# A change to a kernel

A Trainium2 kernel in raw Bass. Each change is traced through the code before it is run; then its result is given, and at the end why.

## The inputs

From the reference program:

~~~python
D_MODEL = 1024
BATCH = 1
SEQ = 512
DEPTH = 1
EPS = 1e-6
A_GROUPS = 8
A_GROUP_DIM = D_MODEL // A_GROUPS
A_WIDTH = A_GROUPS * A_GROUP_DIM
CHUNK = 128
B_HEADS = 8
B_HEAD_DIM = D_MODEL // 16
B_V_DIM = 2 * B_HEAD_DIM
QK_WIDTH = B_HEADS * 2 * B_HEAD_DIM
B_WIDTH = B_HEADS * B_V_DIM
Q_BLOCK = 128
IN_COLS = 2 * A_WIDTH + 2 * QK_WIDTH + B_WIDTH
N_GROUPS = 4
EXPERTS_PER_GROUP = 8
N_EXPERTS = N_GROUPS * EXPERTS_PER_GROUP
TOP_K = 2
D_EXPERT = D_MODEL // 4
MOE_BLOCK = 128
CHUNK_2 = 64
SB_BLOCK = 128
DN_HEADS = 4
DN_DK = 128
DN_DV = 128
DN_CONV = 4
SB_HEADS = 8
SB_DH = 64
DN_WIDTH = DN_HEADS * DN_DV
SB_WIDTH = SB_HEADS * SB_DH
N_BRANCH = 2
A_QKV1 = 2 * DN_HEADS * DN_DK + DN_WIDTH
A_Z1 = A_QKV1 + DN_WIDTH
A_B1 = A_Z1 + DN_HEADS
A_A1 = A_B1 + DN_HEADS
B_QKV1 = A_A1 + 3 * SB_WIDTH
B_Z1 = B_QKV1 + SB_WIDTH
G1 = B_Z1 + N_BRANCH * D_MODEL
PROJ_WIDTH = G1
_drawn_inputs = setup_inputs
def setup_inputs(seed=0):
    out = dict(first_inputs(seed))
    for name, value in second_inputs(seed + 1).items():
        if name != "x":
            out[name + "_2"] = value
    return out
def setup_inputs(seed=0):
    import zlib
    import numpy as np
    out = dict(_drawn_inputs(seed))
    spreads = {}
    factors = {'v_norm_g': 3.841,
     'b_s': 3.051,
     'q_norm_g': 4.395,
     'k_norm_g': 2.943,
     'lambda_k1': 5.281,
     'lambda_q2': 5.657,
     'sub_norm_g': 4.047,
     'b_gate': 3.865,
     'b_rg': 6.009,
     'b_re': 4.889,
     'norm_gain_2': 5.877,
     'b_gate_2': 8.0,
     'dn_out_gain_2': 8.0,
     'sb_q_gain_2': 8.0,
     'sb_k_gain_2': 8.0}
    for name, (base, spread) in spreads.items():
        noise = np.random.default_rng([zlib.crc32(name.encode()), seed]).standard_normal(out[name].shape)
        drawn = base * np.exp(spread * noise) if base else spread * noise
        out[name] = __import__('jax').numpy.asarray(drawn.astype(out[name].dtype))
    for name, factor in factors.items():
        out[name] = (out[name] * factor).astype(out[name].dtype)
    return out
~~~

## The kernel

This version passes the check below. Parts that the changes do not touch are left out, as marked.

~~~python
import collections
from contextlib import ExitStack
import concourse.bass as bass
import concourse.mybir as mybir
F32 = mybir.dt.float32
F32R = mybir.dt.float32r
I32 = mybir.dt.int32
U32 = mybir.dt.uint32
ALU = mybir.AluOpType
ACT = mybir.ActivationFunctionType
AX_X = mybir.AxisListType.X
MUL, ADD, SUB, MAX, MIN = ALU.mult, ALU.add, ALU.subtract, ALU.max, ALU.min
P = 128
BANKS = 8
BANK = 512
EPS = 1e-6
NEG = -1.0e30
class Signal:
    def __init__(self, sem, step=1):
        self.sem, self.step, self.count, self.at, self.counting = sem, step, 0, {}, True
    def mark(self, *event):
        self.count += self.step
        if event:
            assert self.counting or self.at[event] >= self.count, event
            if self.counting:
                self.at[event] = self.count
        return self.sem, self.step
    def also(self, *event):
        if self.counting:
            self.at[event] = self.count
    def now(self):
        return self.sem, self.count
    def __getitem__(self, event):
        event = event if isinstance(event, tuple) else (event,)
        return self.sem, self.at.get(event, 0) if self.counting else self.at[event]
# ... lines 36 to 38 left out
    def wait_ge(self, sem, value):
        if value > self.past.get(sem.name, 0):
            self.past[sem.name] = value
            self.e.wait_ge(sem, value)
class Counting:
    def matmul(self, *a, **k):
        return self
    transpose = activation = preload_act_table_set = matmul
    tensor_tensor = tensor_scalar = scalar_tensor_tensor = tensor_copy = tensor_reduce = reciprocal = matmul
    memset = affine_select = iota = dma_start = indirect_dma_start = wait_ge = then_inc = If = matmul
# ... lines 49 to 54 left out
class Banks:
    def __init__(self):
        self.of = {}
        self.begin()
    def begin(self):
        self.full, self.inside, self.before = collections.deque(range(BANKS)), [None] * BANKS, {}
    def take(self, key):
        b = self.full.popleft()
        self.before[key], self.inside[b], self.of[key] = self.inside[b], key, b
    def filled(self, key):
        self.full.append(self.of[key])
def build(nc, x, norm1_g, w_in, v_norm_g, w_s, b_s, q_norm_g, k_norm_g, lambda_q1, lambda_k1,
# ... lines 67 to 70 left out
    sem = lambda name: ctx.enter_context(nc.semaphore(name))
    sb = lambda name, shape, dt=F32: ctx.enter_context(nc.sbuf_tensor(name, shape, dt))
    SEQ, D = x.shape[1], x.shape[2]
    NT = SEQ // P
    KD = D // P
    HB = 4
    UNIT = 2048
# ... lines 78 to 81 left out
    NG, NE = w_rg.shape[2], w_re.shape[2]
# ... lines 83 to 85 left out
    CAP = 64
    EXTRA = (SEQ * TOPK) // (CAP + 1)
    PAIRS = NE // 2
# ... lines 89 to 91 left out
    SBH, SBD = 8, sb_q_gain_2.shape[1]
    TAPS = conv_w_2.shape[1]
    LEAD = TAPS - 1
    LEVELS = 6
    NB = 2 * DH
    N16 = NT * DH
    NH = DH * DK
    xn_dram = nc.dram_tensor("xn_scratch", [SEQ, D], F32, kind="Internal").ap()
    gate_dram = nc.dram_tensor("gate_scratch", [KD, P, SEQ], F32, kind="Internal").ap()
    x2_dram = nc.dram_tensor("x2_scratch", [SEQ, D], F32, kind="Internal").ap()
    NR, NS = 3, 2
    raw = sb("raw", [P, NR, UNIT])
    with nc.sbuf_tensor("w_plain", [P, 2 * NS, UNIT], F32) as w_plain:
        pass
    whi = sb("whi", [P, NS, UNIT], F32R)
    wlo = sb("wlo", [P, NS, UNIT], F32R)
    with nc.sbuf_tensor("h_plain", [P, 4, UNIT], F32) as h_plain:
        pass
    hthi = sb("hthi", [P, KD, SEQ], F32R)
    htlo = sb("htlo", [P, KD, SEQ], F32R)
    with nc.sbuf_tensor("y_plain", [P, 2, KD, SEQ], F32) as y_plain:
        pass
    yhi = sb("yhi", [P, KD, SEQ], F32R)
    ylo = sb("ylo", [P, KD, SEQ], F32R)
    m_all = sb("merged", [P, KD * SEQ])
    W = sb("work", [P, 4, UNIT])
    T = sb("scratch", [P, 5632])
    C = sb("consts", [P, 1536])
    SM = sb("smalls", [P, 2360])
    SI = sb("small_ints", [P, 192], I32)
    SX = sb("extra_tiles", [P, NE], I32)
    wba_r = sb("wba_r", [P, 2, KD * 2 * DH], F32R)
    vrows = sb("vector_rows", [P, P])
    idx = sb("slot_tokens", [P, COLS], U32)
    PS = ctx.enter_context(nc.psum_tensor("PS", [P, BANKS, BANK], F32))
    def bc(ap, shape):
        return ap.unsqueeze(len(ap.shape)).broadcast_to(shape)
    def as_f32(ap):
        return ap.bitcast(F32)
    def tiles(ap):
        return ap.rearrange("p (i n) -> p i n", i=NT)
    def heads(ap):
# ... lines 134 to 140 left out
    def piece(whole, at, limit, shape):
# ... lines 142 to 144 left out
        a = whole[:, at[0]:at[0] + n]
        at[0] += n
        assert at[0] <= limit, at
# ... lines 148 to 152 left out
    ident, ones, upper, vcols = const(P), const(P), const(P), const(P)
    level = [const(P) for _ in range(LEVELS)]
# ... lines 155 to 157 left out
    def column(name, ap, n):
        at = v_at[0]
# ... lines 160 to 162 left out
    for name, ap, n in (
# ... lines 164 to 170 left out
        at = column(name, ap, n)
        column_loads.append((vrows[at:at + n, :], ap))
    for name, g in (("q1", q_norm_g), ("k1", k_norm_g), ("q2", sb_q_gain_2), ("k2", sb_k_gain_2)):
        at = column(name, g, 1)
# ... lines 175 to 177 left out
    g1, gv, bg, g2, g3, bg2 = (columns[n] for n in ("g1", "gv", "bg", "g2", "g3", "bg2"))
# ... lines 179 to 314 left out
    pe, ve, ac, po = (Signal(sem(f"{n}_done")) for n in ("tensor", "vector", "scalar", "pool"))
# ... lines 316 to 329 left out
    bank = Banks()
    def inside(*key):
        return PS[:, bank.of[key] if not pe.counting else 0, :]
    def emptied(key):
        done = ("out", *(key or ()))
        return ve[done] if done in ve.at else ac[done] if done in ac.at else (pe.sem, 0)
# ... lines 336 to 380 left out
    NAT = tiles(W[:, 0:3, :].rearrange("p a n -> p (a n)"))
    UB = T[:, 1024:1024 + 2 * (SEQ + 4)].rearrange("p (u n) -> p u n", u=2)
    SGB = T[:, 2560:2560 + 2 * SEQ].rearrange("p (u n) -> p u n", u=2)
    CV = W[:, 3, :].rearrange("p (c n) -> p c n", c=HB)
    bat = T[0:NB, 3584:3584 + SEQ]
    ZA = m_all[:, 0:UNIT].rearrange("p (c n) -> p c n", c=HB)
    ZB = m_all[:, UNIT:2 * UNIT].rearrange("p (c n) -> p c n", c=HB)
    places = [T[:, n * BANK:(n + 1) * BANK] for n in range(11)]
# ... lines 389 to 396 left out
    beside_nat = {"qb": raw[:, 1, :], "kb": raw[:, 2, :]}
    PAUSE = 5
    spread = lambda a, i: bc(by_tile(a, i), [P, DH, DK])
    each = lambda a: a.unsqueeze(1).broadcast_to([P, DH, P])
    O = NAT[:, :, 2 * NH:3 * NH]
    sq_out = T[:, 0:UNIT]
    tmp2 = T[:, UNIT:UNIT + 2 * BANK].rearrange("p (u n) -> p u n", u=2)
    SQ2 = T[:, 0:UNIT]
# ... lines 405 to 419 stand in the diff
        def fresh(*key):
            bank.take(key)
            on.wait_ge(*emptied(bank.before[key]))
            return PS[:, bank.of[key], :]
        def turn(o, i):
            n = i.shape[0]
            return e.transpose(o, i, ident[0:n, 0:n])
# ... lines 427 to 430 left out
        def normalise_by_tile(tag):
            on.wait_ge(*po["ident"])
            for k in range(KD):
                bank.take((tag, k))
            for i in range(NT):
                on.wait_ge(*(ve[tag, "xs", i] if i < NT - 1 else ac[tag, "xs", i]))
                for k in range(KD):
                    if i == 0:
                        on.wait_ge(*emptied(bank.before[tag, k]))
                    m = turn(PS[:, bank.of[tag, k], i * P:i * P + P], xs[:, i, k * P:k * P + P])
# ... lines 441 to 451 left out
        def router(i):
            of = slice(i * (NG + NE), (i + 1) * (NG + NE))
# ... lines 454 to 463 left out
        def part(name, b, kh, turned, hi, lo, ready=None, by_k=None):
# ... lines 465 to 467 left out
            for c in range(HB):
# ... lines 469 to 472 left out
                for k in range(HB):
# ... lines 474 to 477 left out
                    if kh == 0 and k == 0:
                        on.wait_ge(*emptied(bank.before[key]))
# ... lines 480 to 495 left out
        def product(name, b, turned, hi, lo, ready=None, by_k=None, first=0):
# ... lines 497 to 499 left out
        def natural_in_steps(name, b, ready):
# ... lines 501 to 503 left out
            for c0 in range(0, HB, 2):
                for c in (c0, c0 + 1):
                    bank.take((name, b, c))
                for kh in range(n):
                    for c in (c0, c0 + 1):
                        cols, key = slice(c * P, c * P + P), (name, b, c)
                        wh, wl = parts[kh]
                        for k in range(HB):
# ... lines 512 to 514 left out
                            if kk == 0:
                                on.wait_ge(*emptied(bank.before[key]))
# ... lines 517 to 526 left out
        on.wait_ge(*po["ident"])
        ps = fresh("vectors")
        e.transpose(ps[:, 0:P], vrows[:, :], ident).then_inc(*pe.mark("vectors"))
# ... lines 530 to 532 left out
        for b in range(2):
            product("va", b, False, hthi, htlo, by_k=lambda k: ve["out", "n1", k])
            if b == 0:
                on.wait_ge(*po["spatial"])
# ... lines 537 to 653 left out
        ps = fresh("biases")
# ... lines 655 to 658 left out
        for _ in part("wo", 1, 0, False, hthi, htlo, by_k=merged):
# ... lines 660 to 673 left out
        ps = fresh("rank")
# ... lines 675 to 677 left out
        e.matmul(rp, upper, both5, start=True, stop=False, skip_group_check=True)
# ... lines 679 to 683 left out
        ps = fresh("info")
# ... lines 685 to 689 left out
        ps = fresh("info weights")
# ... lines 691 to 703 left out
        def up(m, a):
# ... lines 705 to 711 left out
            for k in range(KD):
                for x in range(2):
                    rows_ = slice(x * CAP, x * CAP + CAP)
# ... lines 715 to 726 left out
        def down(m):
            u, j = m % 2, unit["down", m][0]
            w = [raw_place(j + x).rearrange("p (k n) -> p k n", k=2) for x in range(2)]
            for half in range(2):
# ... lines 731 to 735 left out
                for k in range(2):
                    for x in range(2):
                        rows_ = slice(x * CAP, x * CAP + CAP)
# ... lines 739 to 802 left out
        ps = fresh("ba")
# ... lines 804 to 808 left out
        ps = fresh("dta")
# ... lines 810 to 812 left out
        for _ in part("za", 0, 0, True, hthi, htlo, h_ready):
            pass
        ps = fresh("bat")
# ... lines 816 to 821 left out
        for _ in part("za", 0, 1, True, hthi, htlo, h_ready):
            pass
        ps = fresh("sums")
# ... lines 825 to 836 left out
        for _ in part("zb", 0, 0, True, hthi, htlo, h_ready):
# ... lines 838 to 863 left out
        def delta_tile(i):
            kT_, kbT, _, qdT, _, dec, MT, TI, TT, qkT, nwT, GR = sets[i % 2]
# ... lines 866 to 896 left out
            for c in range(2):
                R = slice(64 * c, 64 * c + 64)
# ... lines 899 to 917 left out
                m.then_inc(*pe.mark(("qS", c), i))
# ... lines 919 to 939 left out
        for n, _ in enumerate(part("zb", 0, 1, True, hthi, htlo, h_ready)):
# ... lines 941 to 949 left out
        for _ in beside:
# ... lines 951 to 959 left out
        def product_around(name, b, hi, lo, ready, early):
            j0, n = unit[name, b]
            for c in range(HB):
                bank.take((name, b, c))
            for kh in range(2):
                j = j0 + kh
                wh, wl = halves(j)
                for c in range(HB):
# ... lines 968 to 970 left out
                    if kh == 0:
                        on.wait_ge(*emptied(bank.before[key]))
                    for k in range(HB):
                        kk, cols = kh * HB + k, slice(c * P, c * P + P)
                        m = passes(PS[:, bank.of[key], :], hi[:, kk, cols], lo[:, kk, cols], wh[:, k, :],
                                   wl[:, k, :], kk == 0, kk == KD - 1)
                    if kh:
                        m.then_inc(*pe.mark(*key))
                        bank.filled(key)
                    elif c == HB - 1:
                        m.then_inc(*pe.mark("unit", j))
                if kh == 0:
                    early()
            pe.also("unit", j)
# ... lines 985 to 1042 stand in the diff
            product("u2a", b, True, yhi[:, 0:4, :], ylo[:, 0:4, :], by_k=lambda k: ve["ya2", k])
        for b in range(2):
            product("g2b", b, True, hthi, htlo, h_ready)
        for b in range(2):
            product("u2b", b, True, yhi[:, 4:8, :], ylo[:, 4:8, :], by_k=lambda k: ve["yb2", k])
        for b in range(2):
            product("out", b, False, hthi, htlo, by_k=lambda k: ve["merged2", k])
    def vector(e):
        on = Waits(e)
        tt, ts, stt = e.tensor_tensor, e.tensor_scalar, e.scalar_tensor_tensor
        t_at[0] = TEMPORARIES
        next_unit = [0]
        def settle():
            on.wait_ge(*ve.now())
        def red(o, a, op, neg=False):
            return e.tensor_reduce(o, a, AX_X, op, negate=neg)
        def split():
            j = next_unit[0]
            next_unit[0] += 1
            hi, lo = split_place(j)
            on.wait_ge(*ac["hi", j])
            tt(lo, raw_place(j), as_f32(hi), SUB).then_inc(*ve.mark("lo", j))
        def mean_square(tag, n, count):
            ts(rms_tmp[:, 0:n], stat[tag][0], 1.0 / count, EPS, MUL, ADD).then_inc(*ve.mark("mean", tag))
# ... lines 1067 to 1069 left out
        def inverse_root(tag, n):
            v, _, y, h = (rms_tmp[:, i * 32:i * 32 + n] for i in range(4))
            r = stat[tag][1]
            on.wait_ge(*ac["root", tag])
            stt(h, y, -0.5, y, MUL, MUL).then_inc(*ve.mark())
# ... lines 1075 to 1077 left out
            stt(r, h, 1.5, y, ADD, MUL).then_inc(*ve.mark())
            return r
        def normalise(tag, gains, before=()):
# ... lines 1081 to 1085 left out
            for i in range(NT - 1):
                ts(xs[:, i, :], s[:, i, :], r[:, i:i + 1], None, MUL).then_inc(*ve.mark(tag, "xs", i))
# ... lines 1088 to 1090 left out
            for k in range(KD):
                on.wait_ge(*ac["hi", tag, k])
# ... lines 1093 to 1110 left out
        on.wait_ge(*ac["ba hi"])
        tt(wbal, wba, as_f32(wbah), SUB).then_inc(*ve.mark("ba split"))
        for b in range(2):
# ... lines 1114 to 1126 left out
            for g in range(4):
# ... lines 1128 to 1133 left out
                stt(tiles(tmp), tiles(inside("z", gg)), gv[:, gg:gg + 1],
                    bsb[:, gg * P:gg * P + P].unsqueeze(1).broadcast_to([P, NT, P]), MUL, ADD).then_inc(
# ... lines 1136 to 1139 left out
                on.wait_ge(*ac["ya hi", gg])
                tt(ylo[:, gg, :], tmp, as_f32(yhi[:, gg, :]), SUB).then_inc(*ve.mark("ya", gg))
# ... lines 1142 to 1151 left out
        ts(lam3[0:1, :], lam3[0:1, :], -LAM_INIT, None, ADD).then_inc(*ve.mark("lam"))
        def gains_and_distances():
            on.wait_ge(*pe["nlam"])
            e.tensor_copy(nlam, inside("nlam")[:, 0:1]).then_inc(*ve.mark("out", "nlam"))
            ts(sg8, sg, 1.0 - LAM_INIT, None, MUL).then_inc(*ve.mark())
            for n, a in (("q1", gq8["q1"]), ("q2", gq8["q2"])):
                ts(a, columns[n], HD ** -0.5, None, MUL).then_inc(*ve.mark("gains"))
            on.wait_ge(*po["iota"])
# ... lines 1160 to 1434 left out
        for n in range(2):
            of = slice(n * NT, (n + 1) * NT)
# ... lines 1437 to 1575 left out
        for n in range(2):
            part, tag = NAT[:, :, n * NH:(n + 1) * NH], f"len{n}"
# ... lines 1578 to 1616 left out
        def delta_tile(i):
            kT_, kbT, _, qdT, _, dec, MT, TI, TT, qkT, nwT, GR = sets[i % 2]
# ... lines 1619 to 1635 left out
            for l in range(1, LEVELS):
                if l < LEVELS - 1:
                    on.wait_ge(*pe[("Q", l), i])
                    tt(BT, MT, each(level[l + 1]), MUL).then_inc(*ve.mark("BT", i, l + 1))
# ... lines 1640 to 1657 left out
            for c in range(2):
                R = slice(64 * c, 64 * c + 64)
                on.wait_ge(*pe[("wS", c), i])
                if c:
                    on.wait_ge(*pe[("qS", 0), i])
                elif i:
                    on.wait_ge(*pe[("qS", 1), i - 1])
                settle()
                tt(vn[R], u_[R], heads(inside(("wS", c), i))[R], ADD).then_inc(*ve.mark("out", ("wS", c), i))
# ... lines 1667 to 1669 left out
                on.wait_ge(*pe[("qS", c), i])
# ... lines 1671 to 1688 left out
        def beside_steps():
            for name in ("qb", "kb"):
# ... lines 1691 to 1706 left out
                tt(d, d, bc(r, [P, 32, SBD]), MUL).then_inc(*ve.mark(name, 0, "normed"))
# ... lines 1708 to 1727 left out
        for _ in beside:
# ... lines 1729 to 1739 left out
        for h in range(DH):
# ... lines 1741 to 1743 left out
            stt(tmp2[:, h % 2, :], inside("ya2", h), dng, ZA[:, h, :], MUL, MUL).then_inc(*ve.mark("out", "ya2", h))
            on.wait_ge(*ac["ya2 hi", h])
            tt(ylo[:, h, :], tmp2[:, h % 2, :], as_f32(yhi[:, h, :]), SUB).then_inc(*ve.mark("ya2", h))
        ve.also("delta out")
        split()
        on.wait_ge(*pe["turned", "kb", 0, HB - 1])
# ... lines 1750 to 1781 stand in the diff
            split()
        for b in range(2):
            split()
            for c in range(HB):
                k = b * HB + c
                on.wait_ge(*pe["u2a", b, c])
                on.wait_ge(*ac["out", "g2a", 1, HB - 1])
# ... lines 1789 to 1794 left out
        for b in range(2):
            for _ in range(2):
                if next_unit[0] < UNITS:
                    split()
            for c in range(HB):
                cols = slice(b * BANK, b * BANK + BANK)
# ... lines 1801 to 1804 left out
    def scalar(e):
        on = Waits(e)
        next_unit, table = [0], [None]
        def settle():
            on.wait_ge(*ac.now())
# ... lines 1810 to 1814 left out
        def act(o, i, f, bias=0.0, scale=1.0, accum_out=None):
            need = {ACT.Exp: LOGS, ACT.Ln: LOGS, ACT.Sigmoid: "sigmoid_and_others"}.get(f)
            if need:
                use(need)
            if accum_out is None:
                return e.activation(o, i, f, bias=bias, scale=scale)
            return e.activation(o, i, f, bias=bias, scale=scale, accum_out=accum_out)
        def split():
            j = next_unit[0]
            next_unit[0] += 1
            hi, _ = split_place(j)
            on.wait_ge(*raw_got[raw_slot[j]][j])
            if split_prior[j] is not None:
                on.wait_ge(*pe["unit", split_prior[j]])
            act(hi, raw_place(j), ACT.Copy).then_inc(*ac.mark("hi", j))
        def root(tag, n):
            v, l, y, _ = (rms_tmp[:, i * 32:i * 32 + n] for i in range(4))
            on.wait_ge(*ve["mean", tag])
            act(l, v, ACT.Ln).then_inc(*ac.mark())
            settle()
            act(y, l, ACT.Exp, scale=-0.5).then_inc(*ac.mark("root", tag))
        def normalise(tag, gains, ready, before=()):
# ... lines 1837 to 1846 left out
            act(xs[:, NT - 1, :], s[:, NT - 1, :], ACT.Copy, scale=stat[tag][1][:, NT - 1:NT]).then_inc(
                *ac.mark(tag, "xs", NT - 1))
            on.wait_ge(*ve["out", "vectors"])
            for k in range(KD):
                on.wait_ge(*pe[tag, k])
                act(hthi[:, k, :], inside(tag, k), ACT.Copy, scale=gains[:, k:k + 1]).then_inc(*ac.mark("hi", tag, k))
        def natural_block(name, b, dst, squares, free=()):
            for c in range(HB):
# ... lines 1855 to 1858 left out
                act(o, inside(name, b, c), ACT.Copy).then_inc(*ac.mark("out", name, b, c))
                if squares is not None:
                    settle()
                    act(tiles(squares)[:, c, :], o, ACT.Square).then_inc(*ac.mark())
# ... lines 1863 to 1870 left out
        act(wbah, wba, ACT.Copy).then_inc(*ac.mark("ba hi"))
        for b in range(2):
# ... lines 1873 to 1879 left out
            for c in range(HB):
# ... lines 1881 to 1883 left out
                act(ut[:, c, :], inside("u", b, c), ACT.Copy).then_inc(*ac.mark("out", "u", b, c))
            for g in range(4):
                gg = b * 4 + g
                on.wait_ge(*ve["gated", gg])
                act(yhi[:, gg, :], spat_tmp[:, g % 2, :], ACT.Copy).then_inc(*ac.mark("ya hi", gg))
        on.wait_ge(*ve["lam sums"])
        act(lam2[0:1, :], lam1[0:1, :], ACT.Exp).then_inc(*ac.mark("lam"))
        def gates(name, bias, c0, ready):
            for b in range(2):
                split()
                split()
                for c in range(HB):
                    k = b * HB + c
                    on.wait_ge(*pe[name, b, c])
                    for r in ready:
                        on.wait_ge(*r)
                    act(gate[:, k, :], inside(name, b, c), ACT.Sigmoid, bias=bias[:, c0 + k:c0 + k + 1]).then_inc(
                        *ac.mark("out", name, b, c))
# ... lines 1902 to 1954 left out
        def beside_attention(half):
            for step in range(GATED + KD * 2):
                if step in SPLITS:
                    split()
                at = step % (KD * HB) - HB * HB
# ... lines 1960 to 2139 left out
        def silu_gate(name, free, blocks=range(HB)):
# ... lines 2141 to 2150 left out
        act(ab, ab, ACT.Exp, scale=-1.0).then_inc(*ac.mark())
        settle()
        act(ab, ab, ACT.Ln, bias=1.0).then_inc(*ac.mark())
        act(ea, dta[:, DH:], ACT.Exp).then_inc(*ac.mark("softplus"))
        for n in range(2):
# ... lines 2156 to 2159 left out
            act(tiles(W[:, 3, :]), NAT[:, :, n * NH:(n + 1) * NH], ACT.Square).then_inc(
# ... lines 2161 to 2163 left out
        act(edl, edl, ACT.Exp).then_inc(*ac.mark())
        act(gend, sums[:, 2 * N16:], ACT.Exp).then_inc(*ac.mark())
        act(egc, gc, ACT.Exp).then_inc(*ac.mark("decays"))
        silu_gate("za", lambda c: ve["silu", 10 + c])
        split()
        def turn4(i, name, dst):
            on.wait_ge(*pe[name, i])
            act(dst, heads(inside(name, i)), ACT.Copy).then_inc(*ac.mark("out", name, i))
# ... lines 2172 to 2178 left out
        def weighted(i):
            dec = sets[i % 2][5]
            on.wait_ge(*ve["dec", i])
            act(dec, dec, ACT.Exp).then_inc(*ac.mark("decay", i))
# ... lines 2183 to 2186 left out
        def delta_tile(i):
            kT_, kbT, _, qdT, _, dec, MT, TI, TT, qkT, nwT, GR = sets[i % 2]
            Q = kbT
            Vn = heads(NAT[:, i, 2 * NH:3 * NH])
            on.wait_ge(*(ve["tiles clear"] if i < 2 else ve["finished", i - 2]))
# ... lines 2192 to 2195 left out
            for l in range(1, LEVELS):
# ... lines 2197 to 2199 left out
                act(Q, heads(inside(("Q", l), i)), ACT.Copy).then_inc(*ac.mark("out", ("Q", l), i))
# ... lines 2201 to 2203 left out
            act(nwT, heads(inside("nw", i)), ACT.Copy, scale=-1.0).then_inc(*ac.mark("out", "nw", i))
            yield "state"
            for c in range(2):
                R = slice(64 * c, 64 * c + 64)
# ... lines 2208 to 2213 left out
                on.wait_ge(*pe[("qS", c), i])
                act(Vn[R], heads(inside(("qS", c), i))[R], ACT.Copy).then_inc(*ac.mark("out", ("qS", c), i))
# ... lines 2216 to 2224 left out
        def beside_steps():
            before = None
            for name in ("qb", "kb"):
                dst = tiles(beside_nat[name])
                for c in range(HB):
# ... lines 2230 to 2234 left out
                    if before:
                        on.wait_ge(*ve[before])
                    else:
                        on.wait_ge(*ve["lo", LATE - 2])
                        on.wait_ge(*ve["tiles clear"])
                    before = "sums", name, c
                    act(beside_sq, inside(name, 0, c), ACT.Square).then_inc(*ac.mark("squares", name, c))
                    act(dst[:, c, :], inside(name, 0, c), ACT.Copy).then_inc(*ac.mark("out", name, 0, c))
# ... lines 2243 to 2261 left out
        while chains:
            for c in list(chains):
# ... lines 2264 to 2266 left out
        for _ in beside:
# ... lines 2268 to 2270 left out
        act(tiles(sq_out), O, ACT.Square).then_inc(*ac.mark("o squares"))
        root("dout", N16)
        for h in range(DH):
            on.wait_ge(*ve["out", "ya2", h])
            act(yhi[:, h, :], tmp2[:, h % 2, :], ACT.Copy).then_inc(*ac.mark("ya2 hi", h))
        natural_block("vb", 0, W[:, 0, :], None, [pe["ya2", DH - 1]])
# ... lines 2277 to 2319 stand in the diff
        for k in range(KD):
            ac.also("merged2", "gate", k)
        merge_second(1, "merged2", pe["g2b", 1, HB - 1])
        split()
        split()
    def gpsimd(e):
        on = Waits(e)
        def settle():
            on.wait_ge(*po.now())
        e.memset(ident, 0.0).then_inc(*po.mark())
        settle()
        e.affine_select(out=ident, in_=ident, compare_op=ALU.not_equal, fill=1.0, base=0, pattern=[[-1, P]],
                        channel_multiplier=1).then_inc(*po.mark("ident"))
        settle()
        e.memset(ones, 1.0).then_inc(*po.mark("ones"))
        settle()
        e.affine_select(out=upper, in_=ones, compare_op=ALU.is_gt, fill=0.0, base=0, pattern=[[1, P]],
                        channel_multiplier=-1).then_inc(*po.mark("upper"))
        on.wait_ge(*ws_got["all"])
        e.affine_select(out=wsn, in_=wsn, compare_op=ALU.is_ge, fill=0.0, base=0, pattern=[[0, G_A], [-1, P]],
                        channel_multiplier=1).then_inc(*po.mark("spatial"))
# ... lines 2341 to 2343 left out
        e.iota(dist_i, pattern=[[1, BANK]], base=-(SEQ - P), channel_multiplier=-1).then_inc(*po.mark("iota"))
        on.wait_ge(*ve["dist"])
        e.affine_select(out=dist, in_=dist, compare_op=ALU.is_ge, fill=NEG, base=SEQ - P, pattern=[[-1, BANK]],
                        channel_multiplier=1).then_inc(*po.mark("dist"))
        e.iota(iot_i, pattern=[[1, P]], base=0, channel_multiplier=0).then_inc(*po.mark("count"))
        e.iota(toki, pattern=[[P, NT]], base=1, channel_multiplier=1).then_inc(*po.mark("tokens"))
# ... lines 2350 to 2356 left out
        def gather(m):
# ... lines 2358 to 2361 left out
            e.indirect_dma_start(out=XG[:, m % 2, :], out_offset=None, in_=xn_dram,
                                 in_offset=bass.IndirectOffsetOnAxis(ap=idx[:, m:m + 1], axis=0),
                                 bounds_check=SEQ - 1, oob_is_err=False).then_inc(*xg_got[m % 2].mark(m))
# ... lines 2365 to 2380 left out
        with e.If(v):
# ... lines 2382 to 2385 left out
            for j in range(EXTRA):
                if j:
                    more.wait_ge(*ov_y[j - 1])
                of = idx[:, PAIRS + j:PAIRS + j + 1]
                e.indirect_dma_start(out=oxg, out_offset=None, in_=xn_dram,
                                     in_offset=bass.IndirectOffsetOnAxis(ap=of, axis=0), bounds_check=SEQ - 1,
                                     oob_is_err=False).then_inc(*ov_xg.mark(j))
                more.wait_ge(*ov_ve["down", j, 1])
                e.indirect_dma_start(out=x2_dram, out_offset=bass.IndirectOffsetOnAxis(ap=of, axis=0), in_=oxg,
                                     in_offset=None, bounds_check=SEQ - 1, oob_is_err=False,
                                     compute_op=ADD).then_inc(*ov_y.mark(j))
            more.wait_ge(*ov_y[EXTRA - 1])
        on.wait_ge(*ve["out", "n3", KD - 1])
# ... lines 2399 to 2404 stand in the diff
            s, prior = raw_slot[j], raw_prior[j]
            if prior is None:
                if Y_SLOT <= s < M_SLOT:
                    on.wait_ge(*pe["ub", 1, HB - 1])
                    if s == Y_SLOT + 3:
                        on.wait_ge(*ve["gain", NT - 1])
                elif W_SLOT <= s < Y_SLOT:
                    on.wait_ge(*pe["wo", 1, HB - 1])
                elif M_SLOT <= s < T_SLOT:
                    on.wait_ge(*x1_put["all"])
                    on.wait_ge(*ve["gain", NT - 1])
                elif s >= T_SLOT:
                    on.wait_ge(*ve["overflow"])
                    on.wait_ge(*pe["info weights"])
            elif MOE <= prior < TWO:
                on.wait_ge(*pe["unit", prior])
            elif prior < LATE <= j and s:
                on.wait_ge(*pe["turned", "kb" if s == 2 else "qb", 0, HB - 1])
# ... lines 2423 to 2426 left out
        for i in range(NT):
            e.dma_start(m_all[:, i * D:(i + 1) * D], xv[:, i, :]).then_inc(*x_got[i].mark(i))
# ... lines 2429 to 2457 left out
        on.wait_ge(*ve["merged", "sum", KD - 1])
        e.dma_start(xw, xv).then_inc(*xw_got.mark("all"))
        e.dma_start(g2_rows, norm2_g[0:1, :].broadcast_to([P, D])).then_inc(*g2_got.mark("all"))
# ... lines 2461 to 2476 left out
                        *ov_w.mark(j))
            more.wait_ge(*ov_y[EXTRA - 1])
        on.wait_ge(*yo_put[PAIRS - 1])
        on.wait_ge(*x1_put["all"])
        for i in range(NT):
            e.dma_start(x1[:, i, :], x2_dram[i * P:i * P + P, :]).then_inc(*x2_tile[i].mark(i))
# ... lines 2483 to 2490 stand in the diff
                cols = slice(b * BANK, b * BANK + BANK)
                on.wait_ge(*ve["result", b, c])
                e.dma_start(out[0, c * P:c * P + P, cols], xw[:, c, cols]).then_inc(*out_put.mark())
        on.wait_ge(*out_put.now())
    programs = tensor, vector, scalar, gpsimd, sync
    for program in programs:
# ... lines 2497 to 2500 left out
    with nc.Block() as block:
        @block.sync
        def _(e):
            sync(e)
        @block.tensor
        def _(e):
            tensor(e)
        @block.vector
        def _(e):
            vector(e)
        @block.scalar
        def _(e):
            scalar(e)
        @block.gpsimd
        def _(e):
# ... lines 2516 to 2522 left out
def kernel(**inputs):
# ... lines 2524 to 2528 left out
    for name in INPUTS:
        a = np.ascontiguousarray(inputs[name])
        arrays[f"in_{name}"] = a
        args.append(nc.dram_tensor(f"in_{name}", a.shape, mybir.dt.from_np(a.dtype),
                                   kind="ExternalInput").ap())
    shape = inputs["x"].shape
    args.append(nc.dram_tensor("result", shape, F32, kind="ExternalOutput").ap())
# ... lines 2536 to 2538 left out
~~~

## The check

Each version is built for the chip and then run in the instruction-level simulator with its race detector on. The run must end, and the outputs must be finite and agree with the reference within bounds. A version can fail by a data race, a semaphore race, a deadlock, NaN or inf, wrong values, a read of memory that it has not written, or a refusal by the build. The simulator fills memory that was never written with NaN and refuses most reads of bytes that still belong to an earlier tile.

## Change 1, to the kernel above

~~~diff
--- before.py
+++ after.py
@@ -405,15 +405,20 @@
     qS = W[:, 1, :].rearrange("p (c n) -> p c n", c=HB)
     kS = W[:, 2, :].rearrange("p (c n) -> p c n", c=HB)
     vS = tiles(W[:, 0, :])
-    tri, nones, negm = level[0], level[1], level[2]
+    tri, nones = level[0], level[1]
     widths = [SEQ - P * j for j in range(NT)]
-    offs = [sum(widths[:j]) for j in range(NT)]
-    SPW = sum(widths)
-    SP_ = T[:, 0:2 * SPW].rearrange("p (u n) -> p u n", u=2)
-    A_ = T[:, 2 * SPW:4 * SPW].rearrange("p (u n) -> p u n", u=2)
-    L_ = W[:, 3, :].rearrange("p (u n) -> p u n", u=4)
-    OUT_ = T[:, 4 * SPW:4 * SPW + BANK]
-    backward = list(reversed(range(NT)))
+    offs = {3: 0, 2: P, 1: 3 * P, 0: 6 * P}
+    rounds = [((3, 2), 0, 3 * P), ((1,), 3 * P, 3 * P), ((0,), 6 * P, 4 * P)]
+    sticks = [(pair, *r) for pair in range(SBH // 2) for r in rounds]
+    STICKS, RING, STEEP = len(sticks), 3, 40.0
+    SP_ = T[:, 0:4 * 10 * P].rearrange("p (b u n) -> p b u n", b=2, u=2)
+    shares = [W[:, 3, 8 * P:14 * P], m_all[:, 0:6 * P], m_all[:, 6 * P:12 * P], W[:, 3, 0:8 * P]]
+    shares = [a.rearrange("p (u n) -> p u n", u=2) for a in shares]
+    shares_of = lambda s: shares[s // 3 % 2 if s % 3 == 0 else 1 + s % 3]
+    OUT_ = T[:, 40 * P:40 * P + BANK]
+    stick_banks = lambda s: PS[:, 2 * (s % RING):2 * (s % RING) + 2, :]
+    out_bank = lambda pair: 2 * RING + pair % 2
+    before = dict.fromkeys(range(BANKS))
     TEMPORARIES = t_at[0]
     def tensor(e):
         on = Waits(e)
@@ -985,58 +990,72 @@
         product_around("vb", 0, hthi, htlo, h_ready, delta_output)
         for name in ("qb", "kb"):
             turn_block(name, 0, beside_nat[name], ve[name, 0, "normed"])
-        def stick_scores(h, j):
-            R = slice(64 * (h % 2), 64 * (h % 2) + 64)
-            ps = fresh("stick", h, j)
+        for n in range(BANKS):
+            bank.take(("claimed", n))
+            before[bank.of["claimed", n]] = bank.before["claimed", n]
+        def stick_scores(s):
+            pair, blocks, at, w = sticks[s]
+            z = stick_banks(s)
+            if len(blocks) > 1:
+                on.wait_ge(*ve["cleared", pair])
+            elif s < RING:
+                for u in range(2):
+                    on.wait_ge(*emptied(before[2 * s + u]))
+            else:
+                on.wait_ge(*ac["out", "stick", s - RING])
             on.wait_ge(*ac["out", "turned", "qb", 0, HB - 1])
             on.wait_ge(*ac["out", "turned", "kb", 0, HB - 1])
-            e.matmul(ps[:, 0:widths[j]], kS[R, h // 2, j * P:j * P + P], qS[R, h // 2, j * P:SEQ], start=True, stop=True,
-                     skip_group_check=True).then_inc(*pe.mark("stick", h, j))
-        def stick_weights(h, j):
-            u, ps = h % 2, PS[:, bank.of["stick", h, j], :]
-            on.wait_ge(*ve["keep", h, j])
+            for j in blocks:
+                o = offs[j] - at
+                for u in range(2):
+                    R = slice(64 * u, 64 * u + 64)
+                    m = e.matmul(z[:, u, o:o + widths[j]], kS[R, pair, j * P:j * P + P], qS[R, pair, j * P:SEQ],
+                                 start=len(blocks) == 1, stop=True, skip_group_check=True)
+            m.then_inc(*pe.mark("stick", s))
+        def stick_rest(s):
+            pair, blocks, at, w = sticks[s]
+            z = stick_banks(s)
+            on.wait_ge(*ve["keep", s])
             on.wait_ge(*ve["tri"])
-            e.matmul(ps[:, 0:P], ident, negm, start=False, stop=False, skip_group_check=True)
-            for j2 in range(j, NT):
-                m = e.matmul(ps[:, (j2 - j) * P:widths[j]], tri if j2 == j else nones,
-                             SP_[:, u, offs[j2]:offs[j2] + widths[j2]], start=False, stop=j2 == NT - 1,
-                             skip_group_check=True)
-            m.then_inc(*pe.mark("rest", h, j))
-            bank.filled(("stick", h, j))
-        def stick_values(h):
-            u, pair = h % 2, h // 2
-            if u == 0:
-                fresh("stick out", pair)
-            o3 = tiles(PS[:, bank.of["stick out", pair], :])
-            on.wait_ge(*ac["out", "stick", h, 0])
+            for j in blocks:
+                o = offs[j] - at
+                for j2 in range(j, NT):
+                    for u in range(2):
+                        m = e.matmul(z[:, u, o + (j2 - j) * P:o + widths[j]], tri if j2 == j else nones,
+                                     SP_[:, pair % 2, u, offs[j2]:offs[j2] + widths[j2]], start=False, stop=j2 == NT - 1,
+                                     skip_group_check=True)
+            m.then_inc(*pe.mark("rest", s))
+        def stick_values(pair):
+            b = out_bank(pair)
+            on.wait_ge(*(emptied(before[b]) if pair < 2 else ve["out", "stick out", pair - 2]))
             on.wait_ge(*ac["out", "vb", 0, HB - 1])
-            for i in range(NT):
-                for j in range(i + 1):
-                    lo_ = offs[j] + (i - j) * P
-                    m = e.matmul(o3[:, i, 64 * u:64 * u + 64], A_[:, u, lo_:lo_ + P], vS[:, j, h * SBD:(h + 1) * SBD],
-                                 start=j == 0, stop=j == i)
-            m.then_inc(*pe.mark("stick values", h))
-            if u:
-                bank.filled(("stick out", pair))
-        def stick_out(pair):
-            ps = fresh("yb2", pair)
-            on.wait_ge(*ac["out", "stick out", pair])
-            for i in range(NT):
-                m = turn(ps[:, i * P:i * P + P], OUT_[:, i * P:i * P + P])
-            m.then_inc(*pe.mark("yb2", pair))
-            bank.filled(("yb2", pair))
-        for j in backward:
-            stick_scores(0, j)
-        for h in range(SBH + 1):
-            for j in backward:
-                if h < SBH:
-                    stick_weights(h, j)
-                if h + 1 < SBH:
-                    stick_scores(h + 1, j)
-                if j == NT - 2 and h:
-                    stick_values(h - 1)
-                if j == 0 and h and h % 2 == 0:
-                    stick_out((h - 1) // 2)
+            for s in (3 * pair + 2, 3 * pair + 1, 3 * pair):
+                _, blocks, at, w = sticks[s]
+                on.wait_ge(*po["shares", s])
+                for j in reversed(blocks):
+                    o = offs[j] - at
+                    for u in range(2):
+                        h, rows_ = 2 * pair + u, slice(SBD * u, SBD * u + SBD)
+                        m = e.matmul(PS[rows_, b, j * P:SEQ], vS[:, j, h * SBD:(h + 1) * SBD],
+                                     shares_of(s)[:, u, o:o + widths[j]], start=j == 0, stop=j == NT - 1,
+                                     skip_group_check=True)
+            m.then_inc(*pe.mark("stick values", pair))
+        stick_scores(0)
+        stick_scores(1)
+        for s in range(STICKS):
+            stick_rest(s)
+            if s + 2 < STICKS:
+                stick_scores(s + 2)
+            if s and s % 3 == 0:
+                stick_values(s // 3 - 1)
+        stick_values(SBH // 2 - 1)
+        for s in range(STICKS - RING, STICKS):
+            for u in range(2):
+                bank.inside[2 * (s % RING) + u] = "stick", s
+                bank.full.append(2 * (s % RING) + u)
+        for pair in (SBH // 2 - 2, SBH // 2 - 1):
+            bank.inside[out_bank(pair)] = "stick out", pair
+            bank.full.append(out_bank(pair))
         for b in range(2):
             product("g2a", b, True, hthi, htlo, h_ready)
         for b in range(2):
@@ -1750,32 +1769,56 @@
         settle()
         tt(tri, upper, ones, SUB).then_inc(*ve.mark())
         settle()
-        ts(negm, tri, -NEG, None, MUL).then_inc(*ve.mark())
         ts(nones, ones, -1.0, None, MUL).then_inc(*ve.mark("tri"))
-        split()
-        def stick_softplus(h, j):
-            u, w = h % 2, widths[j]
-            li = h * NT + NT - 1 - j
-            s_ = SP_[:, u, offs[j]:offs[j] + w]
-            on.wait_ge(*ac["softplus", h, j])
-            if h > 1:
-                on.wait_ge(*pe["rest", h - 2, 0])
-            stt(s_, inside("stick", h, j)[:, 0:w], 0.0, L_[:, li % 4, 0:w], MAX, ADD).then_inc(*ve.mark("l", li))
-            settle()
-            tt(s_[:, 0:P], s_[:, 0:P], upper, MUL).then_inc(*ve.mark("keep", h, j))
+        def stick_held(s):
+            pair, blocks, at, w = sticks[s]
+            on.wait_ge(*pe["stick", s])
+            if pair > 1:
+                on.wait_ge(*pe["rest", 3 * pair - 4])
+            ts(SP_[:, pair % 2, :, at:at + w], stick_banks(s)[:, :, 0:w], STEEP, None, MIN).then_inc(
+                *ve.mark("held", s))
+        def stick_softplus(s):
+            pair, blocks, at, w = sticks[s]
+            sp = SP_[:, pair % 2, :, at:at + w]
+            on.wait_ge(*ac["log part", s])
+            tt(sp, stick_banks(s)[:, :, 0:w], sp, MAX).then_inc(*ve.mark())
+            settle()
+            d = SP_[:, pair % 2, :, at:at + len(blocks) * P].rearrange("p u (b n) -> p u b n", b=len(blocks))
+            tt(d, d, upper.unsqueeze(1).unsqueeze(1).broadcast_to([P, 2, len(blocks), P]), MUL).then_inc(
+                *ve.mark("keep", s))
         def stick_out(pair):
-            on.wait_ge(*pe["yb2", pair])
-            tt(OUT_, inside("yb2", pair), ZB[:, pair, :], MUL).then_inc(*ve.mark("out", "yb2", pair))
+            on.wait_ge(*pe["stick values", pair])
+            if pair:
+                on.wait_ge(*ac["yb2 hi", pair - 1])
+                settle()
+            tt(OUT_, PS[:, out_bank(pair), :], ZB[:, pair, :], MUL).then_inc(*ve.mark("out", "stick out", pair))
+        def stick_low(pair):
             on.wait_ge(*ac["yb2 hi", pair])
             tt(ylo[:, 4 + pair, :], OUT_, as_f32(yhi[:, 4 + pair, :]), SUB).then_inc(*ve.mark("yb2", pair))
-        for j in backward:
-            stick_softplus(0, j)
-        for h in range(SBH + 1):
-            for j in backward:
-                if h + 1 < SBH:
-                    stick_softplus(h + 1, j)
-                if j == 0 and h and h % 2 == 0:
-                    stick_out((h - 1) // 2)
+        def stick_clear(pair):
+            if pair:
+                on.wait_ge(*ac["out", "stick", 3 * pair - 3])
+            else:
+                for u in range(2):
+                    on.wait_ge(*emptied(before[u]))
+            e.memset(stick_banks(0)[:, :, 0:3 * P], 0.0).then_inc(*ve.mark("cleared", pair))
+        stick_clear(0)
+        stick_held(0)
+        stick_held(1)
+        for s in range(STICKS):
+            stick_softplus(s)
+            if s > 4 and s % 3 == 2:
+                stick_low(s // 3 - 1)
+            if 0 < s < STICKS - 1:
+                stick_held(s + 1)
+            if s == 1:
+                split()
+            if s % 3 == 1 and s // 3 + 1 < SBH // 2:
+                stick_clear(s // 3 + 1)
+            if s > 3 and s % 3 == 1:
+                stick_out(s // 3 - 1)
+        stick_out(SBH // 2 - 1)
+        stick_low(SBH // 2 - 1)
         ve.also("stick end")
         for b in range(2):
             split()
@@ -2277,43 +2320,34 @@
         turn_block("qb", 0, W[:, 1, :], gq8["q2"], [pe["ya2", DH - 1]])
         split()
         turn_block("kb", 0, W[:, 2, :], columns["k2"], [pe["ya2", DH - 1]])
-        split()
-        def stick_softplus(h, j):
-            w, li = widths[j], h * NT + NT - 1 - j
-            l = L_[:, li % 4, 0:w]
-            on.wait_ge(*pe["stick", h, j])
-            on.wait_ge(*(ve["l", li - 4] if li > 3 else pe["turned", "kb", 0, HB - 1]))
-            act(l, inside("stick", h, j)[:, 0:w], ACT.Abs).then_inc(*ac.mark())
-            settle()
-            act(l, l, ACT.Exp, scale=-1.0).then_inc(*ac.mark())
-            settle()
-            act(l, l, ACT.Ln, bias=1.0).then_inc(*ac.mark("softplus", h, j))
-        def stick_weights(h, j):
-            u, w = h % 2, widths[j]
-            on.wait_ge(*pe["rest", h, j])
-            if h > 1:
-                on.wait_ge(*pe["stick values", h - 2])
-            act(A_[:, u, offs[j]:offs[j] + w], inside("stick", h, j)[:, 0:w], ACT.Exp).then_inc(
-                *ac.mark("out", "stick", h, j))
-        for j in backward:
-            stick_softplus(0, j)
-        for h in range(SBH + 1):
-            for j in backward:
-                if h < SBH:
-                    stick_weights(h, j)
-                if h + 1 < SBH:
-                    stick_softplus(h + 1, j)
-                if j == NT - 2 and h and (h - 1) % 2:
-                    pair = (h - 1) // 2
-                    on.wait_ge(*pe["stick values", h - 1])
-                    if pair:
-                        on.wait_ge(*ve["yb2", pair - 1])
-                    act(OUT_, inside("stick out", pair), ACT.Copy).then_inc(*ac.mark("out", "stick out", pair))
-                if j == 0 and h and h % 2 == 0:
-                    pair = (h - 1) // 2
-                    on.wait_ge(*ve["out", "yb2", pair])
-                    act(yhi[:, 4 + pair, :], OUT_, ACT.Copy).then_inc(*ac.mark("yb2 hi", pair))
-        gates("g2a", bg2, 0, [pe["stick values", SBH - 1], pe["yb2", 3]])
+        def stick_log(s):
+            pair, blocks, at, w = sticks[s]
+            sp = SP_[:, pair % 2, :, at:at + w]
+            on.wait_ge(*ve["held", s])
+            act(sp, sp, ACT.Exp).then_inc(*ac.mark())
+            settle()
+            act(sp, sp, ACT.Ln, bias=1.0).then_inc(*ac.mark("log part", s))
+        def stick_shares(s):
+            pair, blocks, at, w = sticks[s]
+            on.wait_ge(*pe["rest", s])
+            if s // 3 >= (2 if s % 3 == 0 else 1):
+                on.wait_ge(*pe["stick values", s // 3 - (2 if s % 3 == 0 else 1)])
+            act(shares_of(s)[:, :, 0:w], stick_banks(s)[:, :, 0:w], ACT.Exp).then_inc(*ac.mark("out", "stick", s))
+        def stick_high(pair):
+            on.wait_ge(*ve["out", "stick out", pair])
+            act(yhi[:, 4 + pair, :], OUT_, ACT.Copy).then_inc(*ac.mark("yb2 hi", pair))
+        stick_log(0)
+        stick_log(1)
+        for s in range(STICKS):
+            stick_shares(s)
+            if s + 2 < STICKS:
+                stick_log(s + 2)
+            if s == 0:
+                split()
+            if s > 3 and s % 3 == 1:
+                stick_high(s // 3 - 1)
+        stick_high(SBH // 2 - 1)
+        gates("g2a", bg2, 0, [pe["stick values", SBH // 2 - 1]])
         for b in range(2):
             split()
         gates("g2b", bg2, KD, [ve["first merged"]])
@@ -2399,6 +2433,12 @@
         ii, jj = T[:, 0:P].bitcast(I32), T[:, P:2 * P].bitcast(I32)
         e.iota(ii, pattern=[[1, P]], base=0, channel_multiplier=0).then_inc(*po.mark())
         e.iota(jj, pattern=[[0, P]], base=0, channel_multiplier=1).then_inc(*po.mark("distance"))
+        for s in range(STICKS):
+            on.wait_ge(*ac["out", "stick", s])
+            for b, _ in enumerate(sticks[s][1]):
+                d = shares_of(s)[:, :, b * P:b * P + P]
+                e.affine_select(out=d, in_=d, compare_op=ALU.is_gt, fill=0.0, base=0, pattern=[[0, 2], [1, P]],
+                                channel_multiplier=-1).then_inc(*po.mark("shares", s))
     def sync(e):
         on = Waits(e)
         def load(j):
@@ -2483,8 +2523,7 @@
         on.wait_ge(*x2_tile[NT - 1][NT - 1])
         for j in range(TWO + NR, UNITS):
             load(j)
-        on.wait_ge(*pe["yb2", 3])
-        on.wait_ge(*pe["stick values", SBH - 1])
+        on.wait_ge(*pe["stick values", SBH // 2 - 1])
         e.dma_start(xw, x2_dram.rearrange("(i p) d -> p i d", p=P)).then_inc(*x2_got.mark("all"))
         for b in range(2):
             for c in range(HB):
~~~

### Trace

1. The diff in order:
   - Shared names: `negm`, `SPW`, `A_`, `L_` and `backward` go. `offs`, `rounds`, `sticks`, a new `SP_` (T columns 0:5120), `shares` (W[:,3] and m_all), `OUT_` (T 5120:5632), `stick_banks`, `out_bank` and `before` come.
   - Tensor: all eight banks claimed. New `stick_scores`, `stick_rest` and `stick_values`; `stick_out` transposes gone.
   - Vector: `stick_held`, `stick_softplus`, `stick_out`, `stick_low`, `stick_clear` and a new loop; one `split()` moved.
   - Scalar: `stick_log`, `stick_shares`, `stick_high` and a new loop; one `split()` moved; the `g2a` wait changed.
   - Gpsimd: `affine_select` on the shares, marking `"shares", s`.
   - Sync: the wait before the `xw` load drops `pe["yb2", 3]`.

2. Sizes. `sticks` has 4 pairs × 3 rounds, so STICKS = 12. Widths are 512, 384, 256, 128. Round 0 holds blocks 3 and 2 (128 + 256 = 384), round 1 block 1 (384), round 2 block 0 (512). `SP_` takes 2·2·1280 = 5120 columns and `OUT_` 512 more, exactly the 5632 of `scratch`. Shares take 768, 768, 768 and 1024 columns; in W[:,3] they are 1024:1792 and 0:1024, which are disjoint. All fit.

3. Does m_all 0:1536 still hold live ZA? ZA is read by vector's `stt(tmp2...)` for `ya2`. The first write there is `stick_shares(1)`, after `pe["rest", 1]`, after `ve["keep", 1]`, after vector's `settle()` that follows those reads. ZB begins at column 2048, outside every share. Closed.

4. PSUM accumulation. Round 0 uses `start=len(blocks) == 1`, that is False, on banks 0 and 1 zeroed by `stick_clear`. The Trainium skill's PSUM page says a zero seed is safe with the bit set or clear on trn2. Rounds 1 and 2 start True with one block per bank. Is a bank shared by the row tiles of u = 0 and 1? No: u selects the bank. In `stick_values` the first round visited is 3*pair+2, block 0, `start=j == 0`, covering all 512 columns; the u halves write partitions 0:64 and 64:128, separate quadrants. Closed.

5. Operands. Vector's `tt(sp, stick_banks(s)..., sp, MAX)` has one PSUM input. Gpsimd touches only SBUF shares. The values matmul has K = 128, M = 64 and output starts of 0 or 64. Nothing here breaks a stated rule.

6. Bank reuse. `stick_scores(s)` for s ≥ 3 waits either `ac["out", "stick", s - 3]` or `ve["cleared", pair]`, and the clear itself waits `ac["out", "stick", 3 * pair - 3]`. SP_ half pair%2 is rewritten after `pe["rest", 3 * pair - 4]`, the last stick of pair − 2. Share reuse waits `pe["stick values", ...]`: pair − 2 for the alternating buffer, pair − 1 for the other two. These orderings hold.

7. Tensor progress: scores 0, 1; rest 0, scores 2; rest 1, scores 3 (cleared 1); rest 2, scores 4 (out 1); rest 3, scores 5 (out 2), values 0 (shares 2, 1, 0); rest 4, scores 6 (cleared 2); rest 5, scores 7. Gpsimd follows `out stick` in order.

8. Vector, by hand:
   - Before the loop: clear 0, held 0, held 1.
   - s=0: softplus 0.
   - s=1: softplus 1, held 2, split, clear 1.
   - s=2: softplus 2, held 3.
   - s=3: softplus 3, held 4.
   - s=4: softplus 4, held 5, clear 2 (waits out 3), out 0 (waits values 0).
   - s=5: softplus 5, then `if s > 4 and s % 3 == 2: stick_low(s // 3 - 1)` gives low 0, and only afterwards `if 0 < s < STICKS - 1: stick_held(s + 1)` gives held 6.

9. Scalar, by hand:
   - Before the loop: log 0, log 1.
   - s=0: shares 0, log 2, split.
   - s=1: shares 1, log 3.
   - s=2: shares 2, log 4.
   - s=3: shares 3, log 5.
   - s=4: shares 4 (values 0), then `stick_log(s + 2)` = log 6, and only afterwards `if s > 3 and s % 3 == 1: stick_high(s // 3 - 1)` = high 0.

10. Do steps 8 and 9 cross? Log 6 begins with `on.wait_ge(*ve["held", 6])`. Held 6 is marked by vector at s=5, behind low 0. Low 0 begins with `on.wait_ge(*ac["yb2 hi", 0])`, which scalar marks in high 0, behind log 6. Scalar waits for held 6 and vector waits for high 0, each behind the other in its own stream.

11. Could the `Waits` cache drop one of the two? It skips only a value already waited for. Vector's highest scalar value by then is `log part` 5, marked in scalar's s=3 trip; `yb2 hi` 0 is counted after log 6, so it is larger. Scalar's highest vector value up to log 6 is held 5; held 6 follows out 0 and softplus 5 in the count, so it is larger. Both waits are emitted.

12. Could another increment satisfy either? Each engine's own semaphore is the one counted: `ve` by vector instructions, `ac` by scalar ones. With both streams stopped neither count moves. Tensor can finish scores 6, since cleared 2 came at s=4, and rest 5 after keep 5, but then rest 6 needs keep 6. It frees nobody.

13. Does anything fail before this? `xw` and `gates` come later. The lines of earlier bank use and the places of `gate` and `xw` are left out. `gates("g2a")` still follows high 3, which waits ve out 3, so its ZB reads are done.

14. Forecast: the accesses found are ordered and the spaces fit. The cycle between log 6 on scalar and low 0 on vector is in program order, independent of timing, and is met in pair 2's first stick on every schedule. The run should stop there without finishing.

Verdict before the run: it deadlocks (chance of passing: 3 in 100).

### Result

The version produced NaN or inf.

~~~text
NonfiniteError: dt.float32@PS_set:[[4096, 128], [512, 2], [1, 384]]_acted has 2781 nonfinite elements, 2.8289794921875%
~~~

## Trying a fix

The message names a two-bank, 384-column PSUM operand of an activation. 2781 of its 98304 results are nonfinite. That shape fits `stick_shares`, whose `ACT.Exp` reads `stick_banks(s)` before gpsimd's `affine_select` masks `shares`. At a diagonal key at or past its query, `stick_softplus` has zeroed SP, and `tri` sums only keys at or past that key, so `stick_rest` subtracts nothing. Raw z remains, and `Exp` overflows in fp32 above about 88. Zeroing the result afterwards is too late. Removing `negm` and its matmul set this off. The repair must lower these scores before `Exp`; the rest accumulation does so for every round without another pass. Separately, the cycle of step 10, low 0 ahead of held 6, still stands and needs the held first.

~~~diff
--- before.py
+++ after.py
@@ -406,5 +406,5 @@
     kS = W[:, 2, :].rearrange("p (c n) -> p c n", c=HB)
     vS = tiles(W[:, 0, :])
-    tri, nones = level[0], level[1]
+    tri, nones, negm = level[0], level[1], level[2]
     widths = [SEQ - P * j for j in range(NT)]
     offs = {3: 0, 2: P, 1: 3 * P, 0: 6 * P}
@@ -1020,4 +1020,6 @@
             for j in blocks:
                 o = offs[j] - at
+                for u in range(2):
+                    e.matmul(z[:, u, o:o + P], ident, negm, start=False, stop=False, skip_group_check=True)
                 for j2 in range(j, NT):
                     for u in range(2):
@@ -1770,4 +1772,5 @@
         tt(tri, upper, ones, SUB).then_inc(*ve.mark())
         settle()
+        ts(negm, tri, -NEG, None, MUL).then_inc(*ve.mark())
         ts(nones, ones, -1.0, None, MUL).then_inc(*ve.mark("tri"))
         def stick_held(s):
@@ -1808,8 +1811,8 @@
         for s in range(STICKS):
             stick_softplus(s)
+            if 0 < s < STICKS - 1:
+                stick_held(s + 1)
             if s > 4 and s % 3 == 2:
                 stick_low(s // 3 - 1)
-            if 0 < s < STICKS - 1:
-                stick_held(s + 1)
             if s == 1:
                 split()
~~~

Masked scores fall to about -1e30 and their exponentials to zero, while kept scores receive zero. `negm` takes back the constant it had before, and the "tri" wait covers it. Held 6 now precedes low 0, so log 6 and then high 0 can proceed; the same holds for pair 1, and `OUT_` is still read before the next `stick_out`. The left-out places of `gate` and `xw`, and the values product reached late, remain the main risks. Chance of passing: 83 in 100.

The patched version passed the check.

The pass bears out both repairs together: scores masked before `Exp`, and held 6 ahead of low 0. Neither hunk was run alone, nor was the patched version run on a chip. The patch cures the fault, but gives up the removal of the mask matmuls: 32 return, as many as before the change. The `affine_select` pass now rewrites zeros, yet `stick_values` still waits for it. Moving `stick_high` ahead of `stick_log(s + 2)` would also break the cycle.

## Why change 1 failed

The deciding rule, that an activation result must be finite even where a later instruction overwrites it, comes from the message. Before the change, `e.matmul(ps[:, 0:P], ident, negm, ...)` kept it.

The second fault's rule: two in-order streams stop when each waits for a mark that stands behind the other's wait.

On a chip this overflow alone should do no harm: `stick_values` waited for `po["shares", s]`, and `affine_select` overwrites those entries with 0.0 first (not run).

The trace in hindsight. No step visited the values. Step 1 recorded that `negm` goes, yet no step asked what `act(shares_of(s)[:, :, 0:w], stick_banks(s)[:, :, 0:w], ACT.Exp)` receives where the query does not follow the key. Step 4 treated these banks only for accumulation bits and row tiles. Step 13 asked whether anything failed earlier and looked only at later code and left-out lines. The removed `ident, negm` matmul, the factors of 8.0 and an `affine_select` placed after the exponential would have shown it.

Step 14's "The run should stop there" is wrong as the first failure: the non-finite result is likely at stick 0, long before log 6. The cycle of steps 8 to 12 does follow from the printed order. No run met it, because the check stopped first. The patched version lacks it, since `stick_held(s + 1)` now precedes `stick_low`.

To carry over. When a mask moves from before an exponential to after it, bound the unmasked inputs with the printed input scales. A later select can mend the output, but this check rejects a non-finite intermediate.
